# A change to a kernel

A Trainium2 kernel in Tile. Each change is traced through the code before it is run; then its result is given, and at the end why.

## The inputs

From the reference program:

~~~python
D_MODEL = 1024
BATCH = 1
SEQ = 512
DEPTH = 2
N_MIXERS = 2
N_MLA_LAYERS = (DEPTH + 1) // 2
N_SGU_LAYERS = DEPTH // 2
MLA_HEADS = 8
QK_NOPE_DIM = 128
QK_ROPE_DIM = 64
QK_HEAD_DIM = QK_NOPE_DIM + QK_ROPE_DIM
V_HEAD_DIM = 128
Q_LORA_RANK = 256
KV_LORA_RANK = 128
ROPE_THETA = 10000.0
Q_BLOCK = 128
SGU_CHUNK = 128
SGU_WIDTH = 2 * D_MODEL
SGU_GROUPS = 8
SGU_GROUP_DIM = SGU_WIDTH // SGU_GROUPS
FFN_HIDDEN = 4 * D_MODEL
NORM_EPS = 1e-6
LN_EPS = 1e-5
_first_inputs = first_inputs
_narrow_inputs = first_inputs
DEPTH_2 = 4
CTX_LEN = 256
GRID_W = 64
N_MIXERS_2 = 3
N_CONV_LAYERS = (DEPTH_2 + 2) // N_MIXERS_2
N_RWKV_LAYERS = (DEPTH_2 + 1) // N_MIXERS_2
N_ATTN_LAYERS = DEPTH_2 // N_MIXERS_2
CONV_WIDTH = 31
RWKV_HEAD = 64
RWKV_HEADS = D_MODEL // RWKV_HEAD
DECAY_LORA = 64
ICLR_LORA = 64
ATTN_HEAD = 128
ATTN_Q_HEADS = D_MODEL // 64
ATTN_KV_HEADS = ATTN_Q_HEADS // 2
ATTN_GROUP = ATTN_Q_HEADS // ATTN_KV_HEADS
ATTN_QW = ATTN_Q_HEADS * ATTN_HEAD
def setup_inputs(seed=0):
    out = dict(first_inputs(seed))
    for name, value in second_inputs(seed + 1).items():
        if name != "x":
            out[name + "_2"] = value
    return out
def setup_inputs(seed=0):
    import zlib
    import numpy as np
    out = dict(_drawn_inputs(seed))
    spreads = {}
    factors = {'ctx_2': 42.965,
     'c_ctx_2': 22.281,
     'norm_g_2': 8.0,
     'mod_b_2': 8.0,
     'conv_db_2': 8.0,
     'conv_ln_g_2': 8.0,
     'conv_ln_b_2': 8.0,
     'rwkv_w1_2': 64.0,
     'rwkv_w2_2': 64.0,
     'rwkv_a0_2': 8.0,
     'rwkv_a1_2': 8.0,
     'rwkv_a2_2': 8.0,
     'rwkv_k_k_2': 41.72,
     'rwkv_k_a_2': 6.772,
     'rwkv_ln_g_2': 64.0,
     'rwkv_ln_b_2': 64.0,
     'attn_q_g_2': 64.0,
     'attn_k_g_2': 64.0,
     'final_g_2': 8.131,
     'rwkv_w0_2': 8.0,
     'attn_w_in_2': 6.738,
     'attn_w_out_2': 6.753}
    for name, (base, spread) in spreads.items():
        noise = np.random.default_rng([zlib.crc32(name.encode()), seed]).standard_normal(out[name].shape)
        drawn = base * np.exp(spread * noise) if base else spread * noise
        out[name] = jnp.asarray(drawn.astype(out[name].dtype))
    for name, factor in factors.items():
        out[name] = (out[name] * factor).astype(out[name].dtype)
    return out
~~~

## The kernel

This version passes the check below. Parts that the changes do not touch are left out, as marked.

~~~python
from contextlib import ExitStack, contextmanager
import numpy as np
import concourse.bass as bass
import concourse.tile as tile
from concourse import mybir
F32 = mybir.dt.float32
F32R = mybir.dt.float32r
I32 = mybir.dt.int32
AF = mybir.ActivationFunctionType
ALU = mybir.AluOpType
AX = mybir.AxisListType
PSUM = bass.MemoryType.PSUM
P = 128
D = 1024
KT = 8
T = 512
TC = 256
TJ = T + TC
# ... lines 19 to 39 left out
class Stream:
# ... lines 41 to 46 left out
    def pools(self, nm, wst=0, whl=0, hp=0, tp=0, mm=0, W=None, hw=None):
        with ExitStack() as c:
            old = dict(self.__dict__)
            p = lambda n, b, **k: c.enter_context(self.tc.tile_pool(name=nm + n, bufs=b, reuse_waits="tile", side=self.side, **k))
# ... lines 51 to 65 left out
        st = self.wst.tile([P, 1024], F32, name="wst")[:, :cols]
# ... lines 67 to 70 left out
        st = self.load(src, cols) if st is None else st
# ... lines 72 to 81 left out
    def split(self, pr, src, scale=None, bias=None):
# ... lines 83 to 109 left out
        pt = self.mmt()[:, :self.N]
# ... lines 111 to 127 left out
        for _ in range(3):
# ... lines 129 to 134 left out
        pc = self.mmt()
# ... lines 136 to 142 left out
        pr = self.mmt()
# ... lines 144 to 165 left out
    def rstd_of(self, pc, N, nfeat, eps, tag="rs", dst=None):
# ... lines 167 to 170 left out
class Kern:
    def __init__(self, ctx, tc, A):
        self.tc, self.nc, self.A = tc, tc.nc, A
        nc = self.nc
        cp = ctx.enter_context(tc.tile_pool(name="const", bufs=1, reuse_waits="tile"))
        self.sm = ctx.enter_context(tc.tile_pool(name="sm", bufs=4, reuse_waits="tile"))
# ... lines 177 to 180 left out
        self.ident = self.c("ident")
# ... lines 182 to 187 left out
    def open_x(self, n):
        pool = lambda nm, b: self.tc.alloc_tile_pool(name=nm + n, bufs=b, side="right", reuse_waits="tile")
# ... lines 190 to 213 left out
        pc = s.mmt()
# ... lines 215 to 222 left out
    def c(self, name, n=P):
        return self.cst[:, CST[name]:CST[name] + n]
# ... lines 225 to 246 left out
        pm = [ps.tile([P, 512], F32, name=f"pmod{i}", bufs=1) for i in range(2)]
# ... lines 248 to 288 left out
    def conv(self, s, x, l, j, vi):
# ... lines 290 to 292 left out
        with self.tc.tile_pool(name=f"cv{N}", bufs=1, side=s.side, reuse_waits="tile") as cp, \
                self.tc.tile_pool(name=f"cw{N}", bufs=2, side=s.side, reuse_waits="tile") as cw:
            hs = self.mod_h(s, x, l, vi)
            yield 1
            Y = cp.tile([P, KT, N], F32, name="Y")
            sg = cp.tile([P, KT, N], F32, name="sg")
# ... lines 299 to 354 left out
    def conv_x(self, l, j):
        nc, A, s, x, N, H = self.nc, self.A, self.m, self.x, T, 15
        NPE, NPO, NG = 4, 7, 5
        with self.tc.tile_pool(name="cv", bufs=1, reuse_waits="tile") as cp, self.tc.tile_pool(name="cw", bufs=5, reuse_waits="tile") as cw, \
                self.tc.tile_pool(name="dg", bufs=6, reuse_waits="tile") as dg, self.tc.tile_pool(name="cacc", bufs=2, space=PSUM, reuse_waits="tile") as ca:
            s.pool_lo = True
            hs = self.final_norm(s) if l == 0 else self.mod_h(s, x, l, 0)
            Y = cp.tile([P, KT, N], F32, name="Y")
            sg = cp.tile([P, KT, N], F32, name="sg")
# ... lines 364 to 451 left out
    def add_x(self, m, pt, last=True):
# ... lines 453 to 457 left out
    def mla(self):
        nc, tc, A, s = self.nc, self.tc, self.A, self.m
        scale = 192.0 ** -0.5
        with tc.tile_pool(name="mla", bufs=1, reuse_waits="tile") as mp, tc.tile_pool(name="mla2", bufs=2, reuse_waits="tile") as m2, \
                tc.tile_pool(name="mla3", bufs=3, reuse_waits="tile") as m3, s.pools("m", hp=8, tp=2, mm=2), tc.tile_pool(name="pa", bufs=1, space=PSUM, reuse_waits="tile") as pa:
# ... lines 463 to 476 left out
            rs, _ = self.x_rstd(s)
# ... lines 478 to 509 left out
            for m in range(5):
# ... lines 511 to 515 left out
                elif m == 3:
                    kr = mp.tile([P, T], F32, name="kr")
# ... lines 518 to 523 left out
            rq, _ = s.rstd(lat[0:2], T, 256, tag="rsq")
            rk, _ = s.rstd(lat[2:3], T, 128, tag="rsk")
# ... lines 526 to 606 left out
    def ffn(self, l):
        NF = 1
        nc, tc, A, s = self.nc, self.tc, self.A, self.m
        with tc.tile_pool(name="ffn", bufs=9, reuse_waits="tile") as up, tc.tile_pool(name="ffn2", bufs=2, reuse_waits="tile") as f2, s.pools("m", hp=8, tp=2, mm=4):
            hs = self.scaled("norm_ffn", l)
            first = [s.lin1(s.wblk(A["w_up"][l, j]), hs) for j in range(NF)]
            rs, _ = self.x_rstd(s)
# ... lines 614 to 622 left out
            for c in range(4):
                nxt = []
# ... lines 625 to 634 left out
    def sgu(self):
        nc, tc, A, s = self.nc, self.tc, self.A, self.m
        with tc.tile_pool(name="sgu", bufs=1, reuse_waits="tile") as sp, tc.tile_pool(name="sgu2", bufs=2, reuse_waits="tile") as s2, \
                tc.tile_pool(name="sgu8", bufs=9, reuse_waits="tile") as s8, s.pools("m", hp=8, tp=2, mm=2), tc.tile_pool(name="pa", bufs=1, space=PSUM, reuse_waits="tile") as pa:
# ... lines 639 to 650 left out
            vn = sp.tile([P, 4, 2048], F32, name="vn")
            st = sp.tile([P, 4, 4, 6], F32, name="bst")
            for cb in range(4):
                pts = [pa.tile([P, 512], F32, name="pv", bufs=4) for _ in range(4)]
# ... lines 655 to 678 left out
            def u_tile(j):
# ... lines 680 to 685 left out
                pm = s.mmt()
# ... lines 687 to 701 left out
            nxt = []
# ... lines 703 to 712 left out
    def final_norm(self, s):
        nc = self.nc
        pc = s.mmt()
# ... lines 716 to 734 left out
    def joint(self, pq, w, acts, wo=0, ws=P):
        pt = pq.tile([P, 2, 512], F32, name="pj")
# ... lines 737 to 742 left out
        pt = pq.tile([P, 2, 512], F32, name="pj")
# ... lines 744 to 751 left out
        pr = pq.tile([P, 2, 512], F32, name="pj")
# ... lines 753 to 755 left out
    def rwkv_project(self, kd, vd, gd, bd, krd, bkd, pc, xd, xcd):
        nc, tc, A, s = self.nc, self.tc, self.A, self.m
        l = 1
        two = lambda a: a.rearrange("p (a b) -> p a b", a=2)
        ch = lambda a: a.rearrange("p (c t) -> p c t", t=64)
        CE = float(0.5 * np.exp(-0.5))
        NH = 12
        with tc.tile_pool(name="pj", bufs=1, reuse_waits="tile") as pj, s.pools("r", wst=3, whl=2, mm=2), \
                tc.tile_pool(name="hp0", bufs=1, reuse_waits="tile") as hp0, tc.tile_pool(name="pq", bufs=3, space=PSUM, reuse_waits="tile") as pq:
# ... lines 765 to 769 left out
            with tc.tile_pool(name="p1", bufs=1, reuse_waits="tile") as p1:
# ... lines 771 to 792 left out
                with s.pools("rn", tp=2, W=TJ):
# ... lines 794 to 797 left out
                    rx, _ = self.x_rstd(s, tag="rs")
# ... lines 799 to 808 left out
                with tc.tile_pool(name="hp1", bufs=1, reuse_waits="tile") as hp1, tc.tile_pool(name="p2", bufs=2, reuse_waits="tile") as p2:
                    hs += lerp(0, 1, p2)
                    pts = [pq.tile([P, 2, 512], F32, name="pj") for _ in ws]
# ... lines 812 to 831 left out
                    for cb in range(2):
                        if cb == 1:
                            nx = lerp(2, 0, p2)
                        pts = [pq.tile([P, 2, 512], F32, name="pj") for _ in range(3)]
                        for kb in range(4):
                            w = s.wblk(A["rw_v"][cb, kb])
                            for tb in range(6):
                                for kk in range(2):
                                    k = 2 * kb + kk
                                    for i, (a, b) in enumerate(((0, 0), (0, 1), (1, 0))):
                                        nc.tensor.matmul(pts[tb // 2][:, tb % 2], hs[k][a][:, tb * P:(tb + 1) * P],
                                                         w[b][:, kk * 512:(kk + 1) * 512],
                                                         start=k == 0 and i == 0, stop=k == 7 and i == 2)
                        for i in range(3):
                            for j in range(2):
                                t = p2.tile([P, 512], F32, name="kt")
                                nc.scalar.activation(out=t, in_=pts[i][:, j], func=AF.Copy)
                                nc.sync.dma_start(out=vd[2 * (2 * i + j):2 * (2 * i + j) + 2, :, cb * 512:(cb + 1) * 512], in_=t)
                    hs = nx + lerp(2, 1, p2)
                    kv = pj.tile([P, 96], F32, name="kv")
                    nc.vector.tensor_scalar(out=kv, in0=pk[:, :96], scalar1=1e-12, scalar2=None, op0=ALU.add)
                    nc.vector.tensor_copy(out=ky.rearrange("p b h -> p (b h)"), in_=s.rsqrt(kv, pj))
                    self.headcols(pq, ky, kyr)
                    t = p2.tile([16, 1024], F32, name="hr", bufs=1)
                    nc.sync.dma_start(out=t, in_=A["hrow"])
                    nc.scalar.activation(out=hrow, in_=t, func=AF.Copy)
                    for i, nm, fn, pr in ((3, "rw_w1", AF.Tanh, tw), (4, "rw_a1", AF.Copy, xa)):
                        nx = lerp(i, 0, p2)
                        pt = self.joint(pq, s.wblk(A[nm][0]), hs)
                        hs = nx + lerp(i, 1, p2)
                        t = p2.tile([P, TJ], F32, name="kt")
                        nc.scalar.activation(out=two(t), in_=pt, func=fn)
                        s.split(pr, t)
                    for m in range(KT):
                        if m == 1:
                            nx = lerp(5, 0, p2)
                        pt = self.joint(pq, s.wblk(A["rw_g"][m]), hs)
                        t = p2.tile([P, TJ], F32, name="kt")
                        nc.scalar.activation(out=two(t), in_=pt, func=AF.Silu)
                        nc.sync.dma_start(out=gd[m], in_=t)
                    hs = nx + lerp(5, 1, p2)
            with tc.tile_pool(name="p3", bufs=1, reuse_waits="tile") as p3, tc.tile_pool(name="p4", bufs=2, reuse_waits="tile") as p4:
                def keep(nm, src):
                    pr = (p3.tile([P, 1024], F32R, name=nm + "h"), p3.tile([P, 1024], F32R, name=nm + "l"))
# ... lines 876 to 878 left out
                rmask = p3.tile([P, 12, 65], F32, name="rmask")
                nc.gpsimd.memset(rmask, 1.0)
                nc.gpsimd.memset(rmask[:, :, 0:1], 0.0)
                hw = p3.tile([P, 2, 16], F32, name="hw")
                for i, nm in enumerate(("w0", "a0")):
                    nc.vector.tensor_scalar(out=hw[:, i], in0=self.v(nm, 0, 16), scalar1=0.5, scalar2=None, op0=ALU.mult)
                ka = p3.tile([P, 2, 8], F32, name="ka")
                for i, (a, b) in enumerate(((0.5, 0.0), (-0.5, 1.0))):
                    nc.vector.tensor_scalar(out=ka[:, i], in0=self.v("k_a", 0, 8), scalar1=a, scalar2=b, op0=ALU.mult, op1=ALU.add)
                kkh = p3.tile([P, 8], F32, name="kkh")
                nc.vector.tensor_scalar(out=kkh, in0=self.v("k_k", 0, 8), scalar1=0.5, scalar2=None, op0=ALU.mult)
                ce = p3.tile([P, 1], F32, name="ce")
                nc.vector.memset(ce, CE)
                def lora(pr, w, d, m):
                    pt = pq.tile([P, 2, 512], F32, name="pj")
# ... lines 894 to 898 left out
                def project(m):
                    k = p4.tile([P, TJ], F32, name="k")
                    nc.sync.dma_start(out=k, in_=kd[m])
                    pt = self.joint(pq, s.wblk(A["rw_r"][m]), hs)
                    r = p4.tile([P, TJ], F32, name="r")
                    nc.scalar.activation(out=two(r), in_=pt, func=AF.Copy)
                    return k, r
                def chunks(m, k, r):
                    pr = self.headrows(pq, kyr, hrow, m)
                    kk = p3.tile([P, TJ], F32, name="kk")
                    nc.vector.scalar_tensor_tensor(out=two(kk), in0=two(k), scalar=kkh[:, m:m + 1], in1=pr,
                                                   op0=ALU.mult, op1=ALU.mult)
                    kds = []
                    for d in range(2):
                        pt = lora(tw, w2, d, m)
                        L = p4.tile([P, 12, 65], F32, name="L")
# ... lines 915 to 917 left out
                        nc.scalar.activation(out=e, in_=pt.rearrange("p a (c t) -> p a c t", t=64), func=AF.Tanh, scale=0.5,
                                             bias=hw[:, 0, 8 * d + m:8 * d + m + 1])
                        nc.scalar.activation(out=e, in_=e, func=AF.Identity, scale=CE, bias=ce)
                        flat = lambda a: a.rearrange("p c t -> p (c t)")
                        fl = (lambda a: flat(a)[:, ::-1]) if d else flat
                        nc.vector.tensor_tensor_scan(fl(L), flat(rmask), fl(L), 0.0, ALU.mult, ALU.add)
                        em = p3.tile([P, 12, 65], F32, name="em")
                        nc.scalar.activation(out=em, in_=L, func=AF.Exp, scale=-1.0)
                        nc.gpsimd.tensor_copy(out=pc[:, d, m], in_=em[:, :, 0 if d else 64])
                        ep = p3.tile([P, 12, 64], F32, name="ep")
                        nc.scalar.activation(out=ep, in_=L[:, :, o:o + 64], func=AF.Exp)
                        pt = lora(xa, a2, d, m)
                        ta = p4.tile([P, TJ], F32, name="ta")
# ... lines 931 to 939 stand in the diff
                        nc.vector.scalar_tensor_tensor(out=ta, in0=ta, scalar=1.0, in1=kk, op0=ALU.add, op1=ALU.mult)
# ... lines 941 to 1001 stand in the diff
                        nc.sync.dma_start(out=BK[:, d, i].rearrange("p m a t -> p m (a t)"), in_=bkd[d][cc, :, gs])
# ... lines 1003 to 1010 stand in the diff
                            G = pg.tile([P, 4, P], F32, name="G")
                            for q in range(2):
                                m = 2 * mm + q
                                nc.tensor.matmul(G[:, 2 * q:2 * q + 2].rearrange("p e x -> p (e x)"),
                                                 BK[:, d, i, m].rearrange("p a t -> p (a t)"),
# ... lines 1016 to 1045 stand in the diff
                    for blk in range(2):
                        r = slice(32 * blk, 32 * blk + 32)
                        q = slice(64 * d + 32 * blk, 64 * d + 32 * blk + 32)
                        nc.vector.transpose(out=GA[r, u0:u0 + 32, 0, 32 * blk:32 * blk + 32].rearrange("p u t -> p t u"),
                                            in_=LW[q] if d == 0 else LW[q].rearrange("p s t -> p t s"))
                    r = slice(32 * d, 32 * d + 32)
                    q = slice(64 * d + 32 * d, 64 * d + 32 * d + 32)
                    nc.vector.transpose(out=TP[r, u0:u0 + 32].rearrange("p u s -> p s u"),
                                        in_=LW[q].rearrange("p t s -> p s t") if d == 0 else LW[q])
                yield GA, KR, BT, UV, TP
            def merge(GA, KR, BT, UV, TP):
                for d in range(2):
                    a, z = slice(32 * d, 32 * d + 32), slice(32 - 32 * d, 64 - 32 * d)
                    for i in range(2):
                        pm = ptr.tile([P, 12, 32], F32, name="tr")
                        for q in range(12):
                            u = 12 * i + q
                            nc.tensor.matmul(pm[z, q], GA[a, 32 * d + u, 0, z], TP[a, 32 * d + u], start=True, stop=True)
                        u = 32 * d + 12 * i
                        nc.scalar.activation(out=TP[z, u:u + 12], in_=pm[z], func=AF.Copy)
                    for i in range(2):
                        pm = ptr.tile([P, 12, 32], F32, name="tr")
                        for q in range(12):
# ... lines 1069 to 1080 stand in the diff
                        xu.append(X)
                        for h in range(8):
                            nc.tensor.matmul(X[0:64, h], GA[:, d * 32 + 8 * i + h, 0], UV[:, d, i, h], start=True, stop=S0[d] is None)
# ... lines 1084 to 1090 stand in the diff
                        nc.scalar.activation(out=UV[0:64, d, i], in_=xu[d][64:128], func=AF.Copy)
                    for d in range(2):
                        cc = chunk(d, st)
                        u0 = d * 32 + 8 * i
# ... lines 1095 to 1106 stand in the diff
                            if S0[d] is not None:
                                nc.tensor.matmul(SO[hr(h), 1, h // 2], S0[d][:, h // 2], KR[:, d, i, h // 2, h % 2, 64:128], start=False, stop=True)
                        Os = w1.tile([P, 4, 64], F32, name="Os", bufs=3)
# ... lines 1110 to 1128 stand in the diff
        ch = lambda a: a.rearrange("p (c t) -> p c t", t=64)
        with ExitStack() as c:
            pool = lambda n, b=1, **k: c.enter_context(tc.tile_pool(name=n, bufs=b, reuse_waits="tile", **k))
            pe = pool("pe", space=PSUM)
            c.enter_context(s.pools("ro", mm=1))
            pj = pool("pj", 2, space=PSUM)
            pr0, pr2, pr1, qo, qd = (pool(n) for n in ("pr0", "pr2", "pr1", "qo", "qd"))
            o = [[qo.tile([P, 12, 4, 64], F32, name=f"o{d}{g}") for d in range(2)] for g in range(2)]
            yr = [[qd.tile([8, TJ], F32R, name=f"yr0{i}") for i in range(2)]]
            hrow = qd.tile([8, 512], F32R, name="hrow")
            qd.tile([P, 448], F32, name="pad0")
            c.enter_context(s.pools("rw", wst=3, whl=2))
            pr3, qe, qf = pool("pr3"), pool("qe"), pool("qf")
            yr.append([qe.tile([8, TJ], F32R, name=f"yr1{i}") for i in range(2)])
            qe.tile([P, 1600], F32, name="pad1")
            def loads(g):
                for d in (0, 1):
                    for a, z, t in od[d][g]:
# ... lines 1147 to 1150 left out
            def centre(g, m, pq):
                om = o[g][0][:, :, m]
                po = pq.tile([P, 2, 512], F32, name="pj")
                for i in range(2):
                    nc.tensor.matmul(po[:, i, :384], self.c("cent"), om[:, 6 * i:6 * i + 6], start=True, stop=True)
                sq = qd.tile([P, TJ], F32, name="sq")
                nc.scalar.activation(out=two(sq), in_=po[:, :, :384], func=AF.Square)
                nc.scalar.activation(out=om.rearrange("p (a c) t -> p a c t", a=2),
                                     in_=po[:, :, :384].rearrange("p a (c t) -> p a c t", t=64), func=AF.Copy)
# ... lines 1160 to 1167 left out
            def readout(g, i):
                m = 4 * g + i
                t = o[g][1][:, :, i]
                two = lambda a: a.rearrange("p (a c) t -> p a c t", a=2)
                q = qf if i % 2 else qd
                gg, bv = (q.tile([P, TJ], F32, name=n) for n in ("g", "bv"))
                nc.gpsimd.dma_start(out=gg, in_=gd[m])
                nc.gpsimd.dma_start(out=bv, in_=bd[m])
                pr = self.headrows(pe, yr[g], hrow, i)
                nc.vector.scalar_tensor_tensor(out=two(t), in0=two(o[g][0][:, :, i]), scalar=self.v("rw_g", m),
                                               in1=pr.rearrange("p a (c t) -> p a c t", t=64), op0=ALU.mult, op1=ALU.mult)
                nc.vector.scalar_tensor_tensor(out=t, in0=ch(bv), scalar=self.v("rw_b", m), in1=t, op0=ALU.add, op1=ALU.add)
                nc.vector.tensor_tensor(out=t, in0=t, in1=ch(gg), op=ALU.mult)
                pair = s.pair(f"h{m}", pool=(pr0, pr1, pr2, pr3)[m // 2], N=TJ)
                s.split(tuple(ch(a) for a in pair), t)
                ys.append(pair)
# ... lines 1184 to 1190 left out
            t = qd.tile([P, TJ], F32, name="sq")[:8, :512]
            nc.sync.dma_start(out=t, in_=A["hrow"][0:8, 0:512])
            nc.scalar.activation(out=hrow, in_=t, func=AF.Copy)
# ... lines 1194 to 1206 left out
            for m in range(4):
                centre(1, m, pj)
            NW = 2
            ws = [s.wblk(A["rw_o"][m]) for m in range(NW)]
            pts = [pj.tile([P, 2, 512], F32, name="pj") for _ in ws]
# ... lines 1212 to 1219 left out
            for m in range(KT):
                if m >= NW:
                    pts.append(self.joint((pe, pj, pj)[m % 3], s.wblk(A["rw_o"][m]), ys))
                finish(m, pts[m])
    def rwkv(self):
        nc, tc = self.nc, self.tc
        with tc.tile_pool(name="dr", bufs=1, space=bass.MemoryType.DRAM) as dr, \
                tc.tile_pool(name="pcp", bufs=1, reuse_waits="tile") as pcp:
            kd, gd, bd = (dr.tile([KT, P, TJ], F32, name=n) for n in ("kd", "gd", "bd"))
            vd = dr.tile([12, 64, D], F32, name="vd")
            krd = [dr.tile([12, P, KT, 128], F32, name=f"krd{d}") for d in range(2)]
            bkd = [dr.tile([12, P, KT, 128], F32, name=f"bkd{d}") for d in range(2)]
            cuts = (((0, 12), (0, 9, 11, 12)), ((0, 12), (0, 4, 5, 7, 12)))
            od = [[[(a, z, dr.tile([P, z - a, 4, 64], F32, name=f"od{d}{g}{a}")) for a, z in zip(cuts[d][g], cuts[d][g][1:])]
                   for g in range(2)] for d in range(2)]
            xd = dr.tile([P, KT, T], F32, name="xd")
# ... lines 1236 to 1242 stand in the diff
        nc = self.nc
        sw = pool.tile([P, T], F32, name="sw")[:, :N]
        for i in range(4):
            j = i ^ 1
            nc.gpsimd.dma_start(out=sw[32 * i:32 * i + 32], in_=t[32 * j:32 * j + 32])
        nc.vector.tensor_tensor(out=sw, in0=sw, in1=sin, op=ALU.mult)
        nc.vector.tensor_tensor(out=t, in0=t, in1=cos, op=ALU.mult)
        nc.vector.tensor_tensor(out=t, in0=t, in1=sw, op=ALU.add)
    def attn(self):
        nc, tc, A, s = self.nc, self.tc, self.A, self.m
        l = 2
        two = lambda a: a.rearrange("p (a b) -> p a b", a=2)
        scale = 128.0 ** -0.5
        with tc.tile_pool(name="dr2", bufs=1, space=bass.MemoryType.DRAM) as dr, \
                tc.tile_pool(name="at", bufs=1, reuse_waits="tile") as ap, s.pools("a", wst=3, whl=2, hp=8):
# ... lines 1258 to 1261 left out
            kdr = dr.tile([8, P, TJ], F32, name="kdr")
            vdr = dr.tile([8, P, 6, P], F32, name="vdr")
            xs = [s.pair("h") for _ in range(KT)]
            with s.pools("an", tp=2, W=T, mm=2), tc.tile_pool(name="a2", bufs=2, reuse_waits="tile") as a2, \
                    tc.tile_pool(name="ac", bufs=8, reuse_waits="tile") as ac, tc.tile_pool(name="ak", bufs=1, reuse_waits="tile") as ak:
                KK = ak.tile([P, 8, TJ], F32, name="KK")
                cs = [s.pair("c", pool=ac, N=TC) for _ in range(KT)]
# ... lines 1269 to 1278 left out
                with tc.tile_pool(name="pq", bufs=3, space=PSUM, reuse_waits="tile") as pq:
# ... lines 1280 to 1284 left out
                    pend = None
                    for hh in range(0, 8, 2):
# ... lines 1287 to 1289 left out
                        pts = [pq.tile([P, 2, 512], F32, name="pk") for _ in range(2)]
# ... lines 1291 to 1294 left out
                        for h, pt in zip((hh, hh + 1), pts):
                            if pend:
                                ksum(*pend)
                            sq = a2.tile([P, TJ], F32, name="sqk")
                            for i, c in ((1, slice(TC, TJ)), (0, slice(0, TC))):
                                src = pt[:, i, :c.stop - c.start]
                                nc.scalar.activation(out=KK[:, h, c], in_=src, func=AF.Copy)
                                nc.scalar.activation(out=sq[:, c], in_=src, func=AF.Square)
                            pend = h, sq
                    ksum(*pend)
# ... lines 1305 to 1307 left out
                    def keys(h):
                        for i in range(2):
                            pr = s.mmt()
                            for b in range(3):
                                nc.tensor.transpose(pr[:, b * P:(b + 1) * P], y[:, 3 * i + b, h:h + 1].to_broadcast([P, P]), self.ident)
# ... lines 1313 to 1317 left out
                    for cb in range(2):
                        pts = [pq.tile([P, 2, 512], F32, name="pk") for _ in range(3)]
                        for kb in range(4):
                            w = s.wblk(A["at_v"][cb, kb])
                            for tb in range(6):
                                hs, o = (cs, tb * P) if tb < 2 else (xs, tb * P - TC)
                                for kk in range(2):
                                    k = 2 * kb + kk
                                    for i, (a, b) in enumerate(((0, 0), (0, 1), (1, 0))):
                                        nc.tensor.matmul(pts[tb // 2][:, tb % 2], hs[k][a][:, o:o + P], w[b][:, kk * 512:(kk + 1) * 512],
# ... lines 1328 to 1331 left out
                        for tb in range(6):
                            t = a2.tile([P, 4, P], F32, name="vt")
                            nc.scalar.activation(out=t.rearrange("p h v -> p (h v)"), in_=pts[tb // 2][:, tb % 2], func=AF.Copy)
                            nc.sync.dma_start(out=vdr[4 * cb:4 * cb + 4, :, tb].rearrange("h p v -> p h v"), in_=t)
            with s.pools("ab", mm=2), tc.tile_pool(name="a3", bufs=2, reuse_waits="tile") as a3, tc.tile_pool(name="a8", bufs=8, reuse_waits="tile") as a8, \
                    tc.tile_pool(name="pa", bufs=1, space=PSUM, reuse_waits="tile") as pa:
# ... lines 1338 to 1346 left out
                def project(h):
# ... lines 1348 to 1355 left out
                    pc = s.colsum([sq], T)
# ... lines 1357 to 1384 left out
                class Attend:
# ... lines 1386 to 1413 left out
                    def pv(self, half):
# ... lines 1415 to 1430 left out
                ksm, ident = self.sm, self.ident
                for _ in project(0):
                    pass
                outs, nxt = iter(()), project(1)
                next(nxt)
                flip = pv = None
                for h in range(16):
                    at = Attend(h)
                    for qb in range(4):
# ... lines 1440 to 1445 left out
                        if qb == 3 and h < 14:
                            nxt = project(h + 2)
# ... lines 1448 to 1450 left out
                        if qb % 2:
                            pv = lambda at=at, i=qb // 2: at.pv(i)
# ... lines 1453 to 1461 left out
STAGES = ("mla", "ffn0", "sgu", "ffn1", "c0", "rwkv", "attn", "c3", "final")
def build(tc, A, out, upto="final"):
    last = STAGES.index(upto)
    with ExitStack() as ctx:
        K = Kern(ctx, tc, A)
        nc, m, f = tc.nc, K.m, K.f
        run = lambda st: STAGES.index(st) <= last
        with m.pools("m", wst=3, whl=2), tc.tile_pool(name="csp", bufs=1, reuse_waits="tile") as csp:
            K.mod_start(csp)
            with f.pools("f", wst=3), tc.tile_pool(name="fm", bufs=1, side="right", reuse_waits="tile") as fm, \
                    tc.tile_pool(name="fmp", bufs=1, space=PSUM, side="right", reuse_waits="tile") as fmp:
# ... lines 1473 to 1480 left out
            gsp = tc.alloc_tile_pool(name="gsp", bufs=1, side="right", reuse_waits="tile")
            if run("sgu"):
                with f.pools("f", wst=2), tc.tile_pool(name="fm", bufs=1, side="right", reuse_waits="tile") as fm, \
                    tc.tile_pool(name="fmp", bufs=1, space=PSUM, side="right", reuse_waits="tile") as fmp:
# ... lines 1485 to 1502 left out
        if run("final"):
            with m.pools("e", tp=2, mm=2):
                rs, _ = K.x_rstd(m, tag=None)
# ... lines 1506 to 1612 left out
~~~

## The check

Each version is built for the chip and then run in the instruction-level simulator with its race detector on. The run must end, and the outputs must be finite and agree with the reference within bounds. A version can fail by a data race, a semaphore race, a deadlock, NaN or inf, wrong values, a read of memory that it has not written, or a refusal by the build. The simulator fills memory that was never written with NaN and refuses most reads of bytes that still belong to an earlier tile. Tile gives a tile its slot at its first write; tiles of one tag take their slots in the order in which the code first writes them, while other ready work may be reordered; a deadlock over slots is found when the kernel is built.

## Change 1, to the kernel above

~~~diff
--- before.py
+++ after.py
@@ -931,9 +931,9 @@
                         nc.scalar.activation(out=two(ta), in_=pt, func=AF.Tanh, scale=0.5, bias=hw[:, 1, 8 * d + m:8 * d + m + 1])
                         kr = p3.tile([P, 12, 2, 64], F32, name="kr")
                         exc, inc = (em[:, :, 1:65], em[:, :, 0:64]) if d else (em[:, :, 0:64], em[:, :, 1:65])
-                        nc.vector.scalar_tensor_tensor(out=kr[:, :, 0], in0=ch(kk), scalar=2.0, in1=exc, op0=ALU.mult, op1=ALU.mult)
+                        nc.vector.scalar_tensor_tensor(out=kr[:, :, 0], in0=ch(kk), scalar=-2.0, in1=exc, op0=ALU.mult, op1=ALU.mult)
                         nc.vector.tensor_tensor(out=kr[:, :, 1], in0=ch(r), in1=inc, op=ALU.mult)
-                        nc.sync.dma_start(out=krd[d][:, :, m].rearrange("c p t -> p c t"), in_=kr.rearrange("p c a t -> p c (a t)"))
+                        (nc.sync if m < 7 else nc.scalar).dma_start(out=krd[d][:, :, m].rearrange("c p t -> p c t"), in_=kr.rearrange("p c a t -> p c (a t)"))
                         kd_ = p3.tile([P, TJ], F32, name=f"kd{d}")
                         nc.scalar.activation(out=kd_, in_=ta, func=AF.Identity, scale=ka[:, 0, m:m + 1], bias=ka[:, 1, m:m + 1])
                         bk = p3.tile([P, 12, 2, 64], F32, name="bk")
@@ -941,61 +941,52 @@
                         nc.vector.tensor_tensor(out=bk[:, :, 0], in0=ch(ta), in1=ep, op=ALU.mult)
                         nc.vector.tensor_tensor(out=kd_, in0=kd_, in1=k, op=ALU.mult)
                         nc.vector.tensor_tensor(out=bk[:, :, 1], in0=ch(kd_), in1=ep, op=ALU.mult)
-                        nc.sync.dma_start(out=bkd[d][:, :, m].rearrange("c p t -> p c t"), in_=bk.rearrange("p c a t -> p c (a t)"))
+                        (nc.sync if m < 7 else nc.scalar).dma_start(out=bkd[d][:, :, m].rearrange("c p t -> p c t"), in_=bk.rearrange("p c a t -> p c (a t)"))
                         kds.append(kd_)
                         if d == 0:
                             nxt = project(m + 1) if m + 1 < KT else None
-                            if m:
-                                bonus2(*pend.pop())
-                    vn = p4.tile([P, 6, P], F32, name="vn")
-                    nc.sync.dma_start(out=vn, in_=vd.rearrange("(b c) t f -> (c t) b f", c=2)[:, :, m * P:(m + 1) * P])
                     t = p3.tile([P, TJ], F32, name="t")
                     nc.gpsimd.tensor_tensor(out=t, in0=kds[0], in1=kds[1], op=ALU.add)
                     nc.vector.scalar_tensor_tensor(out=t, in0=r, scalar=self.v("r_k", m), in1=t, op0=ALU.mult, op1=ALU.mult)
-                    pend.append((m, t, vn))
+                    (nc.sync if m < 7 else nc.scalar).dma_start(out=bd[m], in_=t)
                     return nxt
-                def bonus2(m, t, vn):
-                    pt = pq.tile([P, 2, 512], F32, name="pj")
-                    for i in range(2):
-                        nc.tensor.matmul(pt[:, i, :384], self.c("bones"), t[:, 384 * i:384 * i + 384], start=True, stop=True)
-                    pv = pq.tile([P, 2, 512], F32, name="pj")
-                    for b in range(6):
-                        nc.tensor.transpose(pv[:, b // 3, (b % 3) * P:(b % 3 + 1) * P], vn[:, b], self.ident)
-                    v = p3.tile([P, TJ], F32, name="v")
-                    nc.scalar.activation(out=two(v), in_=pv[:, :, :384], func=AF.Copy)
-                    nc.vector.tensor_tensor(out=two(v), in0=pt[:, :, :384], in1=two(v), op=ALU.mult)
-                    nc.sync.dma_start(out=bd[m], in_=v)
-                pend = []
                 cur = project(0)
                 for m in range(KT):
                     cur = chunks(m, *cur)
-                bonus2(*pend.pop())
-    def wkv(self, vd, krd, bkd, pc, od):
+    def wkv(self, vd, bd, krd, bkd, pc, od):
         nc, tc = self.nc, self.tc
         NS, NU = 3, 24
+        CUT = (10, 20)
         EO = (0, 2, 4, 6, 1, 3, 5, 7)
         chunk = lambda d, st: st if d == 0 else (3 - st if st < 4 else 15 - st)
-        states = {}
+        states, kept, first = {}, {}, []
         with ExitStack() as c:
             pool = lambda n, b, **k: c.enter_context(tc.tile_pool(name=n, bufs=b, **k, reuse_waits="tile"))
             bts, bks = pool("wbt", 2), pool("wbk", 1)
             kgs = [(pool("wkr0", 1), pool("wga0", 1))]
             w0 = pool("w0", 1)
             kgs.append((pool("wkr1", 1), pool("wga1", 1)))
-            uvs, w1 = pool("wuv", 2), pool("w1", 1)
-            pg, ptr, pch = (pool(n, b, space=PSUM) for n, b in (("pg", 2), ("ptr", 2), ("pch", 1)))
+            uvs = pool("wuv", 2)
+            pg, ptr = (pool(n, 2, space=PSUM) for n in ("pg", "ptr"))
             def prepare(g, b):
-                krs, gas = kgs[g]
-                GA = gas.tile([P, 56, 2, 64], F32, name="GA")
-                nc.gpsimd.memset(GA[0:64, NU:NU + 8, 0], 0.0)
-                KR = krs.tile([P, 2, NS, 4, 2, 128], F32, name="KR")
-                nc.gpsimd.memset(KR[0:64, :, :, :, 1].rearrange("p d i m x -> p (d i m) x"), 0.0)
-                nc.gpsimd.memset(KR[64:128, :, :, :, 0].rearrange("p d i m x -> p (d i m) x"), 0.0)
-                BT = bts.tile([P, 2, NS, 8, 64], F32, name="BT")
-                UV = uvs.tile([P, 2, NS, 8, 64], F32, name="UV")
-                nc.gpsimd.memset(UV[0:64], 0.0)
-                BK = bks.tile([P, 2, NS, 4, 2, 64], F32, name="BK")
+                if b == 0:
+                    krs, gas = kgs[g]
+                    GA = gas.tile([P, 56, 2, 64], F32, name="GA")
+                    nc.gpsimd.memset(GA[:, NU:NU + 8, 0], 0.0)
+                    KR = krs.tile([P, 2, NS, 4, 2, 128], F32, name="KR")
+                    nc.gpsimd.memset(KR[0:64, :, :, :, 1].rearrange("p d i m x -> p (d i m) x"), 0.0)
+                    nc.gpsimd.memset(KR[64:128, :, :, :, 0].rearrange("p d i m x -> p (d i m) x"), 0.0)
+                    kept[g] = GA, KR, bts.tile([P, 2, NS, 8, 64], F32, name="BT"), uvs.tile([P, 2, NS, 8, 64], F32, name="UV")
+                    if g == 0:
+                        kept[2] = bks.tile([P, 2, NS, 4, 2, 64], F32, name="BK")
+                GA, KR, BT, UV = kept[g]
+                BK = kept[2]
                 gs = slice(4 * g, 4 * g + 4)
+                def values(i):
+                    nc.gpsimd.memset(UV[0:64, :, i], 0.0)
+                    for d in range(2):
+                        nc.sync.dma_start(out=UV[64:128, d, i].rearrange("p h v -> p (h v)"),
+                                          in_=vd[chunk(d, NS * b + i), :, 512 * g:512 * g + 512])
                 for i in range(NS):
                     for d in range(2):
                         cc = chunk(d, NS * b + i)
@@ -1003,8 +994,11 @@
                         for e in range(2):
                             r = slice(64 * e, 64 * e + 64)
                             nc.sync.dma_start(out=KR[r, d, i, :, e], in_=krd[d][cc, r, gs])
-                        nc.sync.dma_start(out=UV[64:128, d, i].rearrange("p h v -> p (h v)"), in_=vd[cc, :, 512 * g:512 * g + 512])
-                for i in range(NS):
+                    if b or g:
+                        values(i)
+                    elif i == NS - 1:
+                        for j in range(NS):
+                            values(j)
                     for d in range(2):
                         mask = self.c("mrev" if d else "mfwd")
                         for mm in range(2):
@@ -1016,30 +1010,33 @@
                                                  KR[:, d, i, m].rearrange("p e x -> p (e x)"), start=True, stop=True)
                             u = d * 32 + i * 8 + mm * 4
                             ga = GA[:, u:u + 4].rearrange("p u a t -> p u (a t)")
-                            nc.vector.tensor_tensor(out=ga, in0=G, in1=mask.unsqueeze(1).to_broadcast([P, 4, P]), op=ALU.mult)
+                            with tc.issue_after(first[0].ins) if (g, b) == (1, 0) else ExitStack():
+                                nc.vector.tensor_tensor(out=ga, in0=G, in1=mask.unsqueeze(1).to_broadcast([P, 4, P]), op=ALU.mult)
                         tb = ptr.tile([P, 4, P], F32, name="tr")
                         for m in range(4):
                             nc.tensor.transpose(tb[:, m], BK[:, d, i, m].rearrange("p a t -> p (a t)"), self.ident)
                         nc.scalar.activation(out=BT[:, d, i].rearrange("p h k -> p (h k)"),
                                              in_=tb.rearrange("p m k -> p (m k)"), func=AF.Copy)
-                LA = w0.tile([P, 32, 32], F32, name="LA")
-                LW = w0.tile([P, 32, 32], F32, name="LW")
+                    yield
+                LW = w0.tile([P, 32, 32], F32, name="LW", bufs=2)
                 for d in range(2):
                     for blk in range(2):
                         r = slice(32 * blk, 32 * blk + 32)
                         q = slice(64 * d + 32 * blk, 64 * d + 32 * blk + 32)
                         u0 = 24 * d
-                        nc.vector.transpose(out=LA[q] if d == 0 else LA[q].rearrange("p s t -> p t s"),
+                        nc.vector.transpose(out=LW[q] if d == 0 else LW[q].rearrange("p s t -> p t s"),
                                             in_=GA[r, u0:u0 + 32, 0, 32 * blk:32 * blk + 32].rearrange("p u t -> p t u"))
-                nc.scalar.activation(out=LW, in_=LA, func=AF.Copy, scale=-1.0)
                 for k in range(1, 31):
+                    if k in CUT:
+                        yield
                     n = 31 - k
                     tmp = w0.tile([P, 240], F32, name="tmp")[:, :n * k].rearrange("p (a b) -> p a b", b=k)
                     nc.vector.tensor_tensor(out=tmp, in0=LW[:, k:k + 1, 0:k].to_broadcast([P, n, k]),
-                                            in1=LA[:, k + 1:32, k:k + 1].to_broadcast([P, n, k]), op=ALU.mult)
-                    nc.vector.tensor_tensor(out=LW[:, k + 1:32, 0:k], in0=LW[:, k + 1:32, 0:k], in1=tmp, op=ALU.subtract)
+                                            in1=LW[:, k + 1:32, k:k + 1].to_broadcast([P, n, k]), op=ALU.mult)
+                    last = nc.vector.tensor_tensor(out=LW[:, k + 1:32, 0:k], in0=LW[:, k + 1:32, 0:k], in1=tmp, op=ALU.add)
+                first.append(last)
                 nc.vector.memset(LW.rearrange("p a b -> p (a b)")[:, 0:1024:33], 1.0)
-                yield 1
+                yield
                 TP = w0.tile([64, 56, 32], F32, name="TP")
                 for d in range(2):
                     u0 = 24 * d
@@ -1069,12 +1066,19 @@
                             u = 12 * i + q
                             nc.tensor.matmul(pm[a, q], TP[z, 32 * d + u], GA[z, 32 * d + u, 0, z], start=True, stop=True)
                         u = d * 32 + 12 * i
-                        nc.scalar.activation(out=GA[a, u:u + 12, 0, z], in_=pm[a], func=AF.Copy, scale=-1.0)
-            def chain(g, b, GA, KR, BT, UV, TP):
+                        nc.scalar.activation(out=GA[a, u:u + 12, 0, z], in_=pm[a], func=AF.Copy)
+            def chain(beside, g, b, GA, KR, BT, UV, TP):
                 hr = lambda h: slice(64 * (h % 2), 64 * (h % 2) + 64)
                 for i in range(NS):
                     st = NS * b + i
                     S0 = [states.get((g, d)) for d in range(2)]
+                    decayed = [None, None]
+                    if st and st < 11:
+                        for d in range(2):
+                            decayed[d] = w1.tile([P, 4, 64], F32, name=f"Sd{d}")
+                            cc = chunk(d, st)
+                            nc.gpsimd.tensor_tensor(out=decayed[d], in0=S0[d], in1=pc[:, d, 4 * g:4 * g + 4, cc:cc + 1].to_broadcast([P, 4, 64]),
+                                                    op=ALU.mult)
                     xu, so, Xs = [], [], []
                     for d in range(2):
                         X = pch.tile([P, 8, 64], F32, name=f"xu{d}")
@@ -1084,7 +1088,7 @@
                             if S0[d] is not None:
                                 nc.tensor.matmul(X[0:64, h], KR[:, d, i, h // 2, h % 2, 0:64], S0[d][:, h // 2], start=False, stop=True)
                         Xs.append(w1.tile([64, 8, 64], F32, name=f"Xs{d}"))
-                        nc.scalar.activation(out=Xs[d], in_=X[0:64], func=AF.Copy, scale=-1.0)
+                        nc.scalar.activation(out=Xs[d], in_=X[0:64], func=AF.Copy)
                     for d in range(2):
                         for h in range(8):
                             nc.tensor.matmul(xu[d][64:128, h], GA[0:64, d * 32 + 8 * i + h, 0], Xs[d][:, h], start=True, stop=True)
@@ -1095,12 +1099,12 @@
                         SO = pch.tile([P, 2, 4, 64], F32, name=f"so{d}")
                         if st < 11:
                             for h in EO:
-                                nc.tensor.matmul(SO[hr(h), 0, h // 2], BT[:, d, i, h], UV[:, d, i, h], start=True, stop=S0[d] is None)
-                                if S0[d] is not None:
-                                    nc.tensor.matmul(SO[hr(h), 0, h // 2], self.ident[:, hr(h)], S0[d][:, h // 2], start=False, stop=True)
+                                nc.tensor.matmul(SO[hr(h), 0, h // 2], BT[:, d, i, h], UV[:, d, i, h], start=True, stop=True)
                             Sn = w1.tile([P, 4, 64], F32, name=f"S{g}{d}", bufs=2)
                             for m in range(4):
                                 nc.scalar.activation(out=Sn[:, m], in_=SO[:, 0, m], func=AF.Copy, scale=pc[:, d, 4 * g + m, cc:cc + 1])
+                            if S0[d] is not None:
+                                nc.gpsimd.tensor_tensor(out=Sn, in0=Sn, in1=decayed[d], op=ALU.add)
                             states[g, d] = Sn
                         for h in EO:
                             nc.tensor.matmul(SO[hr(h), 1, h // 2], UV[:, d, i, h], GA[:, u0 + h, 1], start=True, stop=S0[d] is None)
@@ -1110,19 +1114,46 @@
                         nc.scalar.activation(out=Os, in_=SO[:, 1], func=AF.Copy)
                         a, z, t = next(p for p in od[d][g] if p[0] <= cc < p[1])
                         nc.sync.dma_start(out=t[:, cc - a], in_=Os)
+                    beside()
             segs = [(g, b) for b in range(4) for g in range(2)]
-            pr = prepare(*segs[0])
-            next(pr)
-            cur = next(pr)
+            prs = [prepare(*sg) for sg in segs] + [iter(()), iter(())]
+            for _ in range(NS + len(CUT) + 1):
+                next(prs[0])
+            cur = next(prs[0])
+            for _ in range(NS - 1):
+                next(prs[1])
+            with tc.tile_pool(name="wb", bufs=1, reuse_waits="tile") as wb, \
+                    tc.tile_pool(name="pb", bufs=2, space=PSUM, reuse_waits="tile") as pb:
+                two = lambda a: a.rearrange("p (a b) -> p a b", a=2)
+                for m in range(KT):
+                    t = wb.tile([P, TJ], F32, name="t", bufs=2)
+                    nc.scalar.dma_start(out=t, in_=bd[m])
+                    vn = wb.tile([P, 6, P], F32, name="vn")
+                    nc.scalar.dma_start(out=vn, in_=vd.rearrange("(b c) t f -> (c t) b f", c=2)[:, :, m * P:(m + 1) * P])
+                    pt = pb.tile([P, 2, 512], F32, name="pb")
+                    for i in range(2):
+                        nc.tensor.matmul(pt[:, i, :384], self.c("bones"), t[:, 384 * i:384 * i + 384], start=True, stop=True)
+                    pv = pb.tile([P, 2, 512], F32, name="pb")
+                    for b in range(6):
+                        nc.tensor.transpose(pv[:, b // 3, (b % 3) * P:(b % 3 + 1) * P], vn[:, b], self.ident)
+                    v = wb.tile([P, TJ], F32, name="v", bufs=2)
+                    nc.scalar.activation(out=two(v), in_=pv[:, :, :384], func=AF.Copy)
+                    nc.gpsimd.tensor_tensor(out=two(v), in0=pt[:, :, :384], in1=two(v), op=ALU.mult)
+                    nc.scalar.dma_start(out=bd[m], in_=v)
+            w1, pch = pool("w1", 1), pool("pch", 1, space=PSUM)
             for n, sg in enumerate(segs):
-                more = n + 1 < len(segs)
-                if more:
-                    pr = prepare(*segs[n + 1])
-                    next(pr)
+                next(prs[n + 1], None)
+                next(prs[n + 1], None)
                 merge(*cur)
-                nxt = next(pr) if more else None
-                chain(*sg, *cur)
-                cur = nxt
+                def beside():
+                    if beside.i < NS - 1:
+                        next(prs[n + 2], None)
+                        for _ in range(1):
+                            next(prs[n + 1], None)
+                    beside.i += 1
+                beside.i = 0
+                chain(beside, *sg, *cur)
+                cur = next(prs[n + 1], None)
     def rwkv_readout(self, gd, bd, od, xd, xcd):
         nc, tc, A, s = self.nc, self.tc, self.A, self.m
         two = lambda a: a.rearrange("p (a b) -> p a b", a=2)
@@ -1236,7 +1267,7 @@
             xcd = dr.tile([P, KT, TC], F32, name="xcd")
             pc = pcp.tile([P, 2, KT, 12], F32, name="pc")
             self.rwkv_project(kd, vd, gd, bd, krd, bkd, pc, xd, xcd)
-            self.wkv(vd, krd, bkd, pc, od)
+            self.wkv(vd, bd, krd, bkd, pc, od)
             self.open_x("2")
             self.rwkv_readout(gd, bd, od, xd, xcd)
     def rope2(self, t, cos, sin, pool, N):
~~~

### Trace

1. Hunks in order.
- a. `kr[:, :, 0]` scalar goes from 2.0 to -2.0. The `krd` and `bkd` stores move to `nc.scalar` for m = 7.
- b. `bonus2` and `pend` leave `chunks`. The raw `t` is stored to `bd[m]`.
- c. `wkv` gains `bd`. `GA`, `KR`, `BT`, `UV` become one tile per g in `kept[g]`, and `BK` one tile in `kept[2]`. The `GA` memset widens to 128 partitions. `w1` and `pch` open later.
- d. `values(i)` carries the `UV` memset and loads. The G matmuls move into the load loop, with a `yield` per i.
- e. `issue_after(first[0].ins)` for segment (1, 0). `LA` is dropped, `LW` has `bufs=2` and is updated from itself with `ALU.add`. Yields come at k = 10 and 20.
- f. `scale=-1.0` is removed in `merge` and on `Xs`.
- g. `decayed` on GpSimd replaces the identity matmul that added `S0`.
- h. A new driver, and a new bonus block with pools `wb` (SBUF) and `pb` (PSUM, `bufs=2`).
- i. The call passes `bd`.

2. Do the signs agree? The G matmul takes `BK` as stationary and `KR` as moving. `KR[..., 0:64]` holds `kr[:, :, 0]`, so `GA[:, u, 0]` changes sign. Call the old block A; the new one is -A.
- Old: `LW = -LA`, then `LW -= LW[k] * LA[:, k]`, with `LA` = A.
- New: `LW` starts at -A, then `LW += LW[k] * LW[:, k]`. Step k writes columns `0:k` only. Column k is first changed at step k+1, so at step k it still holds -A, and the product equals the old one.
- `merge`: the off-diagonal block of `GA` is already negated, so the dropped `scale=-1.0` is accounted for.
- `X`: both terms, `GA[..., 0]` times `UV` and `KR[..., 0:64]` times `S0`, are negated, which matches the dropped scale on `Xs`. The first term also reads `GA[0:64]`, but against `UV[0:64]`, which `values` zeroes.
The arithmetic is unchanged.

3. Is the state update the same? Old: `Sn = pc * (BT·UV + S0)`. New: `Sn = pc * BT·UV`, plus `decayed = S0 * pc[..., cc]`. For st = 0, `S0` is None and neither line runs. For st = 1 to 10, both run with the same `cc = chunk(d, st)`. For st = 11, `Sn` is not formed. `decayed`, `S0` and `Sn` come from `w1`, an SBUF pool, and `pc` from `pcp`, also SBUF. These two GpSimd instructions have legal operands.

4. Do the generator counts match? `prepare` yields 3 times for i, 2 for `CUT`, once after the diagonal memset, and a 7th time with the tuple.
- `prs[0]`: `NS + len(CUT) + 1` = 6 steps, then the 7th gives `cur`.
- `prs[1]`: 2 steps before the loop. At n = 0 it takes 2 more, then 2 in `beside` (`beside.i` = 0, 1), and `cur = next(...)` is the 7th.
- `prs[2]` gets its first 2 in `beside` at n = 0, and the pattern repeats.
- At n = 7, `prs[8]` and `prs[9]` are empty iterators and return None.
Every segment delivers its tuple on the right call.

5. Is `first[0]` defined when used? `first.append(last)` runs in step 6 of `prs[0]`, before the first `next(prs[1])`. The index is valid.

6. Does the shared buffer of segment n+2 overwrite what chain n still needs? Segments n and n+2 have the same g. `beside` after chain step i = 0 runs `prepare` step i = 0, and after i = 1 runs step i = 1. Step i = 2 runs at the head of trip n+1, after chain n is fully traced. Each writes slice i of `KR`, `UV`, `BT` and `GA[:, d*32 + 8*i ...]`, which chain step i has finished reading in program order. Tile orders these accesses by the tile's history. `BK[:, d, i]` is consumed inside the step that loads it.

7. Does the `GA` pad stay valid when the memset runs only for b = 0? The transposes back write `GA[r, u0:u0 + 32, 0, ...]`: units 0 to 31 for d = 0 and 24 to 55 for d = 1, so both cover pad units 24 to 31. On later segments the pad holds solved values from the previous pass, not zeros. After the transpose each unit is its own partition of `LW`, and the printed lines of `merge` and `chain` use units `32*d + 0..23` only. The pad is written before its first read and stays finite. Growth over three further solves is possible but feeds no output.

8. PSUM banks during the bonus block. `pg`: `[P, 4, 128]` fp32 = 2 KiB, 2 bufs, 2 banks. `ptr`: 2 banks. `pb`: `[P, 2, 512]` fp32 = 4 KiB, 2 bufs, 4 banks. The sum is 8 of 8. `pch` opens after `pb` closes and takes `xu0`, `xu1`, `so0`, `so1`, 4 banks. Both phases fit. The SBUF total cannot be formed from the printed lines.

9. Who writes `bd[m]` before the new read? `chunks` stores `t` to `bd[m]` for m = 0 to 7. The bonus block loads it, and later stores `v` over it; the readout reads the final value. `bd` is a DRAM pool tile, tracked by Tile. Per trip, `pt` and `pv` take the two `pb` slots and both are released within the trip, so no slot cycle forms.

10. Operands of the last compute line in the bonus block. The removed line was `nc.vector.tensor_tensor(out=two(v), in0=pt[:, :, :384], in1=two(v), op=ALU.mult)`. The new line is `nc.gpsimd.tensor_tensor(out=two(v), in0=pt[:, :, :384], in1=two(v), op=ALU.mult)`. Where does `pt` live? `pt = pb.tile([P, 2, 512], F32, name="pb")`, and `pb` is opened with `space=PSUM`. Only `pv` is evacuated, by the ScalarE copy into `v`; `pt` is read directly as `in0`. The Trainium skill, "PSUM — Partial Sum Buffer", states that GpSimd has neither a read nor a write port on PSUM and that any GpSimd instruction with a PSUM operand fails the compiler back end's verifier. The engine is named explicitly, so no engine choice reroutes it. The instruction is traced at m = 0 on every build and is illegal.

11. Remaining places. The DMAs moved to `nc.scalar` are plain fp32 copies with no cast, legal from that queue. `UV` for segment (0, 0) is filled for j = 0 to 2 at i = 2, well before `chain`. `w1` and `pch` are bound before `chain` is first called, and `prepare` and `merge` do not use them.

12. Weighing. Signs, generator counts, buffer reuse and PSUM banks close. The GpSimd read of the PSUM tile `pt` in step 10 is certain on every schedule and is met at build time, ahead of any simulated race or value error. A space shortfall or slot cycle from unprinted lines cannot be shown. The forecast is a refusal by the build.

Verdict before the run: the build refuses it (chance of passing: 2 in 100).

### Result

The version was refused by the build.

~~~text
ValueError: I-15868 (InstTensorTensor): ins[0], tensor 'pb_15856', is in PSUM, which the Pool engine (nc.gpsimd) cannot read or write, and the compiler refuses it. Issue this instruction on nc.vector or nc.scalar, or give it a tensor in SBUF
  line 1640, in kernel: build(tc, aps, out)
  line 1528, in build: K.rwkv()
  line 1270, in rwkv: self.wkv(vd, bd, krd, bkd, pc, od)
  line 1141, in wkv: nc.gpsimd.tensor_tensor(out=two(v), in0=pt[:, :, :384], in1=two(v), op=ALU.mult)
~~~

## Trying a fix

Step 10 found this fault. The message's `ins[0]`, tensor 'pb_15856', is `pt` from pool `pb`, read at line 1141 by `nc.gpsimd`. VectorE can read that one PSUM input beside `v` in SBUF. The other printed `nc.gpsimd` arithmetic takes SBUF tiles.

~~~diff
--- before.py
+++ after.py
@@ -1139,5 +1139,5 @@
                     v = wb.tile([P, TJ], F32, name="v", bufs=2)
                     nc.scalar.activation(out=two(v), in_=pv[:, :, :384], func=AF.Copy)
-                    nc.gpsimd.tensor_tensor(out=two(v), in0=pt[:, :, :384], in1=two(v), op=ALU.mult)
+                    nc.vector.tensor_tensor(out=two(v), in0=pt[:, :, :384], in1=two(v), op=ALU.mult)
                     nc.scalar.dma_start(out=bd[m], in_=v)
             w1, pch = pool("w1", 1), pool("pch", 1, space=PSUM)
~~~

VectorE may read `pt` from PSUM, and `v` is in SBUF, so the refusal should go and the product is the old one. The multiply now shares VectorE's queue with the solve, but it frees `pt` without waiting for a later `pb` tile, so no new slot cycle appears. The left risk is a fault behind the refusal, such as the SBUF total or the reuse of `kept` tiles. A pass is likely. Chance of passing: 86 in 100.

The patched version passed the check.

The run confirms that the build takes the VectorE multiply, and that the outputs agree in the simulator, without a run on a chip. The patch cures the fault, because no GpSimd operand lies in PSUM. It gives up the move of this one multiply to GpSimd and keeps the rest of the change. The pass does not prove any other hunk alone. One phrase of the try is false: the multiply does wait for a later `pb` tile, because it reads `v`, which is copied from `pv`, and `pv` is first written after `pt`. There is still no slot cycle, because `pb` has `bufs=2`, so `pv` does not need the slot of its own trip's `pt`.

## Why change 1 failed

GpSimd can neither read nor write PSUM: the message and the Trainium skill, "PSUM — Partial Sum Buffer", agree on it. Before the change the same operands were legal, because the multiply ran on VectorE, which reads PSUM, and had only one PSUM input. The build refuses the failing version, so no program exists for it and nothing reaches a chip.

The trace in hindsight. Step 10 decided it, by testing the pool of `pt` against the new engine. Step 2 is false in one phrase: the new product `tmp` is the negative of the old one, and it is the update, with `ALU.add` in place of `ALU.subtract`, that equals the old update; its conclusion stands. Step 7 allows for growth in the `GA` pad, but there is none. The pad starts at zero, so every product in its solve is zero and only the diagonal is set to 1.0. The next solve reads nothing on that diagonal, and the pad blocks written back stay identity matrices. The counts in steps 4 and 8 hold: 3 + 2 + 1 + 1 = 7 yields, and 2 + 2 + 4 = 8 banks. The patched version differs from the failing one only in the engine of this multiply, so its pass settles, for the check, the doubts on SBUF space and slot cycles that steps 8 and 12 left open.

To carry over. When an instruction is moved to `nc.gpsimd`, follow every operand, the output included, back to its pool and confirm that none is opened with `space=PSUM`; a matmul result has to be copied to SBUF by ScalarE or VectorE first, or the instruction kept on an engine that reads PSUM.
